# A change to a kernel

A Trainium2 kernel in raw Bass. Each change is traced through the code before it is run; then its result is given, and at the end why.

## The inputs

From the reference program:

~~~python
D_MODEL = 1024
BATCH = 1
SEQ = 256
DEPTH = 2
DEC_BATCH = 1
DEC_SEQ = 64
PAST_LEN = 512
CHUNK = 64
EPS = 1e-6
NEG_INF = -1e30
POOL_WINDOWS = (2, 4, 8, 16)
POOL_GROUPS = 4
POOL_GROUP_DIM = D_MODEL // 8
POOL_WIDTH = POOL_GROUPS * POOL_GROUP_DIM
POOL_HIST = 16 - 1
SWA_HEADS = 8
SWA_KV_HEADS = 2
SWA_HEAD_DIM = 64
SWA_GROUP = SWA_HEADS // SWA_KV_HEADS
SWA_WIDTH = SWA_HEADS * SWA_HEAD_DIM
SWA_KV_WIDTH = SWA_KV_HEADS * SWA_HEAD_DIM
WINDOW = 128
WINDOW_CHUNKS = WINDOW // CHUNK
BAND = WINDOW + CHUNK
NUM_BUCKETS = 32
MAX_DISTANCE = 128
MLA_HEADS = 8
MLA_NOPE_DIM = 64
MLA_ROPE_DIM = 32
MLA_QK_DIM = MLA_NOPE_DIM + MLA_ROPE_DIM
MLA_V_DIM = 64
MLA_Q_LORA = 384
MLA_KV_LORA = 256
MLA_WIDTH = MLA_HEADS * MLA_V_DIM
ROPE_THETA = 10000.0
Q_BLOCK = 128
N_BRANCH = 3
D_FF = -(-8 * D_MODEL // (3 * 256)) * 256
OFF_SWA_Q = POOL_WIDTH
OFF_SWA_K = OFF_SWA_Q + SWA_WIDTH
OFF_SWA_V = OFF_SWA_K + SWA_KV_WIDTH
OFF_MLA_Q = OFF_SWA_V + SWA_KV_WIDTH
~~~

The reference program's inputs, by name, type and shape:

~~~text
x_prompt: float32 [1, 256, 1024]
x_sample: float32 [1, 64, 1024]
cache_mla_latent: float32 [2, 1, 512, 256]
cache_mla_krope: float32 [2, 1, 512, 32]
cache_swa_k: float32 [2, 1, 128, 2, 64]
cache_swa_v: float32 [2, 1, 128, 2, 64]
state_pool: float32 [2, 1, 15, 512]
rel_bias: float32 [32, 8]
norm_mix: float32 [2, 1024]
w_in: float32 [2, 1024, 5024]
pool_w: float32 [2, 4, 128, 128]
pool_scale: float32 [2, 512]
swa_q_norm: float32 [2, 64]
swa_k_norm: float32 [2, 64]
swa_sink: float32 [2, 8]
mla_q_norm: float32 [2, 384]
mla_w_qup: float32 [2, 384, 768]
mla_kv_norm: float32 [2, 256]
mla_w_kvup: float32 [2, 256, 1024]
mla_qk_q_norm: float32 [2, 96]
mla_qk_k_norm: float32 [2, 96]
w_branch_pool: float32 [2, 512, 1024]
w_branch_swa: float32 [2, 512, 1024]
w_branch_mla: float32 [2, 512, 1024]
w_out: float32 [2, 1024, 1024]
norm_ffn: float32 [2, 1024]
w_gate_up: float32 [2, 1024, 5632]
w_down: float32 [2, 2816, 1024]
~~~

## The kernel

This version passes the check below. Parts that the changes do not touch are left out, as marked.

~~~python
import math
from contextlib import ExitStack
import concourse.bass as bass
import numpy as np
from concourse import mybir
F32 = mybir.dt.float32
F32R = mybir.dt.float32r
ALU = mybir.AluOpType
ACT = mybir.ActivationFunctionType
AX = mybir.AxisListType
ds = bass.ds
DEPTH, D, SEQ, DEC, PAST = 2, 1024, 256, 64, 512
T = SEQ + DEC
KC = D // 128
DFF = 2816
FC = DFF // 128
EPS = 1e-6
CHUNK, WINDOW, BAND = 64, 128, 192
MH, QK, NOPE, ROPE = 8, 96, 64, 32
NKEY = SEQ + DEC + PAST
KP = NKEY // 2
SK = (DEC + PAST) // 2
KB = -(-NKEY // 128)
POOLS = (2, 4, 8, 16)
HIST = 15
FULLW = HIST + SEQ + HIST + DEC
MSCALE = 1.0 / math.sqrt(QK)
U_KVK, U_KVV, U_KV, U_KR, U_QL, U_POOL, U_SK, U_SV, U_SQ, U_PW, U_QUP, U_GATE, U_MERGE, U_OUT, U_FFN, U_DOWN = (
    0, 1, 2, 4, 5, 8, 12, 13, 14, 18, 19, 22, 46, 58, 66, 110)
NU = 132
RING = 4
LEAD = 3
EARLY = 6
WARM = 4
T_KV, T_KR, T_QL, T_POOL, T_SK, T_SV, T_SQ, T_TV, T_PY, T_Q, T_ATT, T_MERGE, T_FFN = (
    0, 2, 3, 6, 10, 11, 12, 16, 18, 22, 30, 71, 87)
NT = 131
ITEMS, SW_ITEMS = 9, 5
BR_GATES = 12
def gate_unit(g):
    return U_GATE + (g if g < BR_GATES else BR_GATES + 3 * (g - BR_GATES))
def branch_unit(b, r):
    return U_GATE + BR_GATES + 3 * r + 1 + b
def gate_tile(g):
    if g < BR_GATES:
        return T_ATT + g + (0 if g < 2 else (g - 2) // 2)
    return T_ATT + BR_GATES + SW_ITEMS + 6 * (g - BR_GATES)
def branch_tile(b, m):
    return T_ATT + BR_GATES + SW_ITEMS + 6 * (m // 2) + 1 + 2 * b + m % 2
def item_tile(i):
    return T_ATT + (4 + 3 * i if i < SW_ITEMS else BR_GATES + SW_ITEMS + 6 * (i - SW_ITEMS) + 5)
N_KV, N_Q, N_SWK, NNORM = 0, 1, 2, 3
NSTAT = NNORM + 2
C_MIX, C_FFN, C_PS, C_SWQ, C_SWK, C_MQ, C_MKV, C_GQ, C_GK, C_SINK, NPAR = 0, 8, 16, 20, 21, 22, 25, 27, 28, 29, 33
K_ONES, K_BLK, K_ID, K_TAB, K_COR, K_EPS, K_ROW, K_NEG, NCST = 0, 128, 256, 384, 704, 768, 770, 898, 962
CACHED = 4
KEY0 = (320, 448, 576, 704, 0, 128, 192)
VSLOT = (3, 4, 5, 6, 0, 1, 2)
HALF = 64
def fresh(kb):
    return slice(0 if kb < KB - 1 else HALF, 128)
def stored(u):
    l, r = divmod(u, NU)
    return l * NU + (r + 6 if r < 2 else r - 2 if r < 8 else r)
VBLK = (0, 64, 128, 256, 320)
PCHUNK = ((1, 256, 0), (0, 192, 640), (0, 0, 768), (1, 0, 1024))
TURNED = (0, 640, 768, 1024, 896, 1152)
SWA = [(0, 64, 0, 0, None), (0, 128, 0, 0, None), (0, 192, 0, 1, 0), (64, 192, 1, 2, 1), (256, 192, 3, 4, 2)]
# ... lines 69 to 122 left out
        self.swq_root = sem("swq_root")
# ... lines 124 to 146 left out
        self.pt_full = sem("pt_full")
        self.pt_copied = sem("pt_copied")
        self.pt_copied_act = sem("pt_copied_act")
# ... lines 150 to 170 left out
def trunk(nc, w_all, x_in, par_in, cst_in, rb_in, oh_in, lat_in, kr_in, swk_in, swv_in, hist_in,
          y_out, lat_out, kr_out, k_out, v_out, pool_out, scratch):
    base = [(nc.sbuf_base + 63) // 64 * 64]
    def at(name, shape, dt, offset):
        return nc.alloc_sbuf_tensor_at(name, shape, dt, offset=offset)
    def size(shape):
        return int(np.prod(shape[1:])) * 4
    def sb(name, shape, dt=F32):
        t = at(name, shape, dt, base[0])
        base[0] += (size(shape) + 31) // 32 * 32
        return t
    X = sb("X", [128, KC, T])
    AH = sb("AH", [128, KC, T], F32R)
    AL = sb("AL", [128, KC, T], F32R)
    raw = sb("raw", [128, RING, 1024])
    rW = base[0]
    WH = sb("WH", [128, RING, 1024], F32R)
    WF = at("WF", [128, KC, 64], F32, rW + U_KR % RING * 4096)
    WL = sb("WL", [128, RING, 1024], F32R)
# ... lines 190 to 196 left out
    rw = sb("rw", [128, 20])
# ... lines 198 to 202 left out
    SQ = at("SQ", [128, 4, T], F32, r0)
# ... lines 204 to 207 left out
    V = sb("V", [128, 7, 512])
    rQ = base[0]
    Q = sb("Q", [QK, MH, T])
# ... lines 211 to 224 left out
    BH = at("BH", [128, KC, T], F32R, r1)
    BL = at("BL", [128, KC, T], F32R, r1 + KC * T * 4)
# ... lines 227 to 232 left out
    G = sb("G", [128, 16, T])
# ... lines 234 to 236 left out
    PTs = sb("PTs", [128, 512])
# ... lines 238 to 249 left out
    WKH = at("WKH", [128, 2, 1024], F32R, o)
    WKL = at("WKL", [128, 2, 1024], F32R, o + 8192)
# ... lines 252 to 276 left out
    psum = nc.alloc_psum_tensor("psum", [128, 8, 512], F32)
    s = Signals(nc.alloc_semaphore)
    raw_ready = [nc.alloc_semaphore(f"raw_ready{i}") for i in range(RING)]
    DVE_STEPS, POOL_STEPS = 41, 11
    def tbank(t):
        return 4 + t % 4
    def kbank(kb):
        return 4 + 2 * (kb % 2)
    def sbank(idx):
        return (2, 2, 2, 3, 0)[idx]
    def home(u):
        r = u % NU
        return (WKH[:, r, :], WKL[:, r, :]) if r < U_KV else (WH[:, u % RING, :], WL[:, u % RING, :])
    def col(c, l, rows=slice(0, 128), n=1):
        return par[rows, ds(l * NPAR + c, n)]
# ... lines 292 to 325 left out
    def even_bank(i):
        return 3 if i < SW_ITEMS - 1 else tbank(item_tile(i) + 1)
    def window_out(i, tp):
        b = tbank(item_tile(i))
        out = psum[:, b, tp * 128:tp * 128 + 128] if SWA[i][4] is None else psum[:, (even_bank(i), b)[tp], 0:128]
        return out.rearrange("p (h q) -> p h q", h=2)
# ... lines 332 to 392 left out
    def _(pe):
        mm = nc.tensor.matmul
        def products(out, slot, c0, cols, high, low, first, last):
            mm(out, WH[:, slot, c0:c0 + cols], high, start=first, stop=False)
            mm(out, WH[:, slot, c0:c0 + cols], low, start=False, stop=False)
            return mm(out, WL[:, slot, c0:c0 + cols], high, start=False, stop=last)
        def open_tile(l, t):
            if t in (T_KR, T_QL):
                pe.wait_ge(s.v_ready if t % 2 else s.kn_ready, l * KB + CACHED)
            elif T_POOL <= t < T_POOL + 4:
                pe.wait_ge(s.v_ready if t % 2 else s.kn_ready, l * KB + KB - (1 if t < T_POOL + 2 else 0))
            elif t >= 4:
                pe.wait_ge(s.tile_free, l * NT + t - 3)
        def dense(l, u, t, between=None):
            open_tile(l, t)
            pe.wait_ge(s.split_ready, l * NU + u + 1)
            out = psum[:, tbank(t), 0:T]
            for k in range(KC):
                if k == KC // 2 and between is not None:
                    between()
                last = products(out, u % RING, k * 128, 128, AH[:, k, :], AL[:, k, :], k == 0, k == KC - 1)
            last.then_inc(s.tile_full, 1)
        def latent_sum(l):
            b = stat_bank(l, N_KV + 1)
            pe.wait_ge(s.sq_kv, l + 1)
            for m in range(2):
                last = mm(psum[:, b, 0:T], ones, SQ[:, m, :], start=m == 0, stop=m == 1)
            last.then_inc(s.stat_full, 1)
# ... lines 421 to 437 left out
        def stat_bank(l, idx):
            if idx >= 4:
                pe.wait_ge(s.std_ready, l * NSTAT + idx - 3)
            return sbank(idx)
        def stat_one(l, n, sem, value, mat, rows, sq, width):
            b = stat_bank(l, n + 1)
            pe.wait_ge(sem, value)
            mm(psum[0:rows, b, 0:width], mat, sq, start=True, stop=True).then_inc(s.stat_full, 1)
        def stat_mix(l, which):
            b = stat_bank(l, 0 if which == 0 else NSTAT - 1)
            pe.wait_ge(s.cst_in, 32)
            pe.wait_ge(s.sq_used, 16 * l + 8 * which + 8)
            mm(psum[:, b, 0:T], ones, ssum[:], start=True, stop=True).then_inc(s.stat_full, 1)
        def turn_rope(l, part):
            if part == 0:
                pe.wait_ge(s.id_in, 16)
                pe.wait_ge(s.cache_kr, 16 * l + 16)
            else:
                pe.wait_ge(s.kr_ready, l + 1)
            for kb in ((0, 1, 2, 3), (4, 5, 6))[part]:
                last = nc.tensor.transpose(psum[:, 3, kb * ROPE:(kb + 1) * ROPE],
                                           krT[64:96, KEY0[kb]:KEY0[kb] + 128], ident[64:96, 64:96])
            last.then_inc(s.kr_turned, 1)
        def rope_columns(l):
            open_tile(l, T_KR)
            pe.wait_ge(s.split_ready, l * NU + U_KR + 1)
            for k in range(KC):
                half = slice(k % 2 * 64, k % 2 * 64 + 64)
                last = mm(psum[half, tbank(T_KR), 0:T], WF[:, k, :], X[:, k, :], start=k < 2, stop=k >= KC - 2)
            last.then_inc(s.tile_full, 1)
# ... lines 468 to 544 left out
            def sample():
                for j in range(2):
                    for hq in range(2):
                        h = 2 * (i - 5) + hq
                        last = mm(psum[hq * 64:hq * 64 + 64, 2 + j, 0:SK], Q[0:QK, h, SEQ:T],
                                  Kt[0:QK, h, SEQ + j * SK:SEQ + (j + 1) * SK], start=True, stop=True)
                return last
            def prompt():
                for b, (bank, c0, _) in enumerate(PCHUNK):
                    nk = (b + 1) * CHUNK
                    for hq in range(2):
                        h = 2 * (i - 5) + hq
                        last = mm(psum[hq * 64:hq * 64 + 64, bank, c0:c0 + nk], Q[0:QK, h, b * CHUNK:b * CHUNK + CHUNK],
                                  Kt[0:QK, h, 0:nk], start=True, stop=True)
                return last
# ... lines 560 to 568 left out
        def turn(l, i):
            if i == 0:
                pe.wait_ge(s.mq_root, l + 1)
            pe.wait_ge(s.p_norm, l * ITEMS + i + 1)
            tr = nc.tensor.transpose
            if i < 5:
                second = SWA[i][4]
                for t in range(4):
                    k0 = 64 if second is not None and t % 2 else 0
                    last = tr(psum[:, 2, t * 128:t * 128 + 128], Ps[:, t, k0:k0 + 128], ident)
                if second is not None:
# ... lines 580 to 583 left out
            else:
                for b, c0 in enumerate(TURNED):
                    tr(psum[:, b // 3, b % 3 * 128:b % 3 * 128 + 128], Pm[:, c0:c0 + 128], ident)
                for kk in range(4):
                    last = tr(psum[:, 2, kk * 128:kk * 128 + 128], Pm[:, 128 + kk * 128:256 + kk * 128], ident)
            last.then_inc(s.pt_full, 1)
        def values(l, i):
            t = item_tile(i)
            open_tile(l, t)
            pe.wait_ge(s.pt_copied, l * ITEMS + i + 1)
            b = tbank(t)
            if i == 0:
                pe.wait_ge(s.tile_free, l * NT + T_TV + 2)
            if i == SW_ITEMS - 1:
                pe.wait_ge(s.tile_free, l * NT + t - 2)
            if i < 5:
                first, second = SWA[i][2:4], SWA[i][4]
                dims = [slice(kv * 64, kv * 64 + 64) for kv in range(2)]
                if second is None:
                    for kv in range(2):
                        last = mm(psum[dims[kv], b, 0:256], Vs[:, first[0], dims[kv]], PTs[:, kv * 256:kv * 256 + 256],
                                  start=True, stop=True)
                else:
                    pe.wait_ge(s.pt_copied_act, 7 * l + i - 1)
                    for tp in range(2):
                        rows = slice(tp * 64, tp * 64 + 64)
                        for kv in range(2):
                            mm(psum[dims[kv], (even_bank(i), b)[tp], 0:128], V2[rows, second, dims[kv]],
                               P2[rows, kv * 128:kv * 128 + 128], start=True, stop=False)
                    for tp in range(2):
                        for kv in range(2):
                            c = (2 * kv + tp) * 128
                            last = mm(psum[dims[kv], (even_bank(i), b)[tp], 0:128], Vs[:, first[tp], dims[kv]],
                                      PTs[:, c:c + 128], start=False, stop=True)
            else:
                pe.wait_ge(s.pt_copied_act, 7 * l + i - 1)
                if i == SW_ITEMS:
                    pe.wait_ge(s.pad_rows, l + 1)
                rows = [slice(0, 64), slice(64, 128)]
                cols = [slice((2 * (i - 5) + hq) * 64, (2 * (i - 5) + hq) * 64 + 64) for hq in range(2)]
                pt = PTm[:, 0:768].rearrange("k (c q) -> k c q", c=6)
                for hq in range(2):
                    mm(psum[rows[hq], b, 0:64], V[0:64, 0, cols[hq]], pt[0:64, 0, rows[hq]], start=True, stop=True)
                for hq in range(2):
                    mm(psum[rows[hq], b, 64:256], V[:, 0, cols[hq]], pt[:, 1:4, rows[hq]], start=True, stop=False)
                for hq in range(2):
                    mm(psum[rows[hq], b, 128:256], V[:, 1, cols[hq]], pt[:, 4:6, rows[hq]], start=False, stop=True)
                for kk in range(5):
                    for hq in range(2):
                        c = 768 + kk * 128 + hq * 64
                        p = PTm[:, c:c + 64] if kk < 4 else pt[:, 0, rows[hq]]
                        last = mm(psum[rows[hq], b, SEQ:T], V[:, (3, 4, 5, 6, 2)[kk], cols[hq]], p,
                                  start=kk == 0, stop=kk == 4)
            last.then_inc(s.tile_full, 1)
        def gate(l, g):
            if g == BR_GATES:
                pe.wait_ge(s.tile_free, l * NT + item_tile(SW_ITEMS - 1) + 1)
            dense(l, gate_unit(g), gate_tile(g))
        def branch(l, u, t, yh, yl, k0):
            pe.wait_ge(s.split_ready, l * NU + u + 1)
            for m2 in range(2):
                open_tile(l, t + m2)
                for k in range(4):
                    last = products(psum[:, tbank(t + m2), 0:T], u % RING, (4 * m2 + k) * 128, 128,
                                    yh[:, k0 + k, :], yl[:, k0 + k, :], k == 0, k == 3)
                last.then_inc(s.tile_full, 1)
        def ffn_pair(l, j, q0):
            for q in (q0, q0 + 1):
                t = T_FFN + q
                pe.wait_ge(s.tile_free, l * NT + j * 4 + (t - 3))
                pe.wait_ge(s.split_ready, l * NU + j * 4 + (U_FFN + q + 1))
                slot = (U_FFN + q) % RING
                for k in range(KC):
                    last = products(psum[:, tbank(t), 0:T], slot, k * 128, 128, AH[:, k, :], AL[:, k, :],
                                    k == 0, k == KC - 1)
                last.then_inc(s.tile_full, 1)
# ... lines 660 to 662 left out
        for l in range(DEPTH):
# ... lines 664 to 756 left out
            for r in range(4):
# ... lines 758 to 760 left out
                if r == 0:
                    pe.wait_ge(s.tile_free, l * NT + item_tile(ITEMS - 1) + 1)
                branch(l, u0 + 2, t0 + 2, yAH, yAL, 4)
            two_dense(l, U_OUT, (0, 1), BH, BL, s.m_ready, 8 * l, s.wo_full)
# ... lines 765 to 797 left out
    def _(act):
        A = nc.scalar.activation
        def high(l, u):
            act.wait_ge(raw_ready[u % RING], (l * (NU // RING) + u // RING + 1) * 16)
            if u >= RING + U_KV and not NU <= u < NU + U_KV:
                act.wait_ge(*used(l, u - RING))
            nc.scalar.copy(home(u)[0], raw[:, u % RING, :]).then_inc(s.high_ready, 2 if u == U_QL else 1)
        def rope_half(l):
            act.wait_ge(s.tile_full, l * NT + T_KR + 1)
            nc.scalar.copy(krt[64:128, 1, :], psum[0:64, tbank(T_KR), 0:T]).then_inc(s.kr_half, 1)
        def cached_first(l):
            lat = lat_in[ds(l, 1)].rearrange("a p c n -> (a p) c n")
            act.dma_start(ckv[:, :, T:T + 128], lat[:, :, 0:128]).then_inc(s.cache_lat[0], 16)
            act.dma_start(krT[64:96, T:NKEY], kr_in[ds(l, 1)].rearrange("a p n -> (a p) n")).then_inc(s.cache_kr, 16)
        def cached_rest(l):
            lat = lat_in[ds(l, 1)].rearrange("a p c n -> (a p) c n")
            act.dma_start(ckv[:, :, T + 128:NKEY], lat[:, :, 128:PAST]).then_inc(s.cache_lat[1], 16)
        def cached_high(l, part):
            keys = (slice(T, T + 128), slice(T + 128, NKEY))[part]
            act.wait_ge(s.cache_lat[part], 16 * l + 16)
            nc.scalar.copy(ckvH[:, :, keys], ckv[:, :, keys]).then_inc(s.ckv_cache_high, 1)
        def norm_chunk(l, which, k, high=True, square=True):
            if high:
                act.wait_ge(s.x_ready, 16 * l + 8 * which + k + 1)
                A(AH[:, k, :], X[:, k, :], ACT.Copy, scale=col((C_MIX, C_FFN)[which] + k, l)).then_inc(s.h_high, 1)
            if square:
                if k >= 4:
                    act.wait_ge(s.sq_used, 16 * l + 8 * which + k - 3)
                A(SQ[:, k % 4, :], X[:, k, :], ACT.Square).then_inc(s.sq_ready, 1)
        def window_query(l, t):
            act.wait_ge(s.tile_free, l * NT + T_SQ + t + 1)
            A(sqw[:, t // 2, :, t % 2 * 64:t % 2 * 64 + 64], qsr[:, t, :].rearrange("p (c q) -> p c q", c=5), ACT.Square) \
                .then_inc(s.sq_swq, 1)
            A(qw[:, t // 2, :, t % 2 * 64:t % 2 * 64 + 64], qsr[:, t, :].rearrange("p (c q) -> p c q", c=5), ACT.Copy,
              scale=col(C_SWQ, l)).then_inc(s.qz_ready, 1)
        def root(l, n, rows, width, count, e=eps):
            idx = n + 1
            act.wait_ge(s.stat_full, l * NSTAT + idx + 1)
            if n == 0:
                act.wait_ge(s.rstd_ready, 2 * l + 1)
            if n >= 2:
                act.wait_ge(s.stat_applied, l * NNORM + n - 1)
            A(stdk[0:rows, n % 2, 0:width], psum[0:rows, sbank(idx), 0:width], ACT.Sqrt, scale=1.0 / count,
              bias=e[0:rows]).then_inc(s.std_ready, 1)
        def rope_rows(l, part):
            b0, b1 = ((0, CACHED), (CACHED, KB))[part]
            act.wait_ge(s.kr_turned, 2 * l + part + 1)
            src = psum[:, 3, b0 * ROPE:b1 * ROPE].rearrange("p (b d) -> p b d", b=b1 - b0)
            nc.scalar.copy(krn[:, b0:b1, :], src).then_inc(s.kr_rows, 1)
            A(krs[:, b0:b1, :], src, ACT.Square).then_inc(s.kr_square, 1)
        def key_square(l, kb):
            act.wait_ge(s.kn_full, l * KB + kb + 1)
            if kb >= 2:
                act.wait_ge(s.k_ssq, l * KB + kb - 1)
            A(sqn[:, kb % 2, :], psum[:, kbank(kb), :], ACT.Square).then_inc(s.k_square, 1)
        def value_copy(l, kb):
            rows = fresh(kb)
            act.wait_ge(s.v_full, l * KB + kb + 1)
            nc.scalar.copy(V[rows, VSLOT[kb], :], psum[rows, kbank(kb) + 1, :]).then_inc(s.v_ready, 1)
        def key_root(l, kb):
            if kb in (0, CACHED):
                act.wait_ge(s.kr_mean, 2 * l + (1 if kb == 0 else 2))
            act.wait_ge(s.k_ssq, l * KB + kb + 1)
            A(rk[:, kb, :], ssq[:, kb, :], ACT.Sqrt, scale=1.0 / QK, bias=krm[:, 1, kb:kb + 1]).then_inc(s.k_std, 1)
        def key_columns(l, kb):
            r0 = fresh(kb).start
            if kb == 0:
                act.wait_ge(s.gains, l + 1)
            act.wait_ge(s.kt_full, 2 * (l * KB + kb) + 1)
            A(Kt[0:QK, 0:4, KEY0[kb] + r0:KEY0[kb] + 128],
              psum[0:QK, 0, :].rearrange("p (h n) -> p h n", h=4)[:, :, r0:128], ACT.Copy,
              scale=kgain[0:QK]).then_inc(s.kt_act, 1)
        def query_sine(l, h):
            act.wait_ge(s.q_turned, 8 * l + h + 1)
            nc.scalar.copy(Q[64:96, h, :], psum[96:128, tbank(T_Q + h), 0:T]).then_inc(s.q_plain, 1)
        def root_stream(l, which):
            idx = 0 if which == 0 else NSTAT - 1
            act.wait_ge(s.stat_full, l * NSTAT + idx + 1)
            A(stdk[:, 0, 0:T], psum[:, sbank(idx), 0:T], ACT.Sqrt, scale=1.0 / D, bias=eps).then_inc(s.std_ready, 1)
        def gate_tanh(l, g):
            act.wait_ge(s.tile_free, l * NT + gate_tile(g) + 1)
            A(G[:, g, :], G[:, g, :], ACT.Tanh, scale=0.5).then_inc(s.gate_ready, 1)
        def softmax_exp(l, i):
            act.wait_ge(s.s_sub, l * ITEMS + i + 1)
            if i < 5:
                nk = SWA[i][1]
                A(small[:, 12:16], small[:, 8:12], ACT.Exp)
                for t in range(4):
                    ins = A(Ps[:, t, 0:nk], Ps[:, t, 0:nk], ACT.Exp, bias=small[:, 4 + t:5 + t],
                            accum_out=small[:, 16 + t:17 + t])
                ins.then_inc(s.p_ready, 1)
                return
            c = 5 * (i - SW_ITEMS)
            for k, (b, c0, p0) in enumerate(PCHUNK):
                n = (k + 1) * CHUNK
                A(Pm[:, p0:p0 + n], psum[:, b, c0:c0 + n], ACT.Exp, scale=rq[:, c + k:c + k + 1],
                  bias=small[:, 24 + k:25 + k], accum_out=small[:, 8 + k:9 + k])
            A(Pm[:, 64:640].rearrange("p (a n) -> p a n", a=2), psum[:, 2:4, 0:SK], ACT.Exp, scale=rq[:, c + 4:c + 5],
              bias=small[:, 28:29], accum_out=small[:, 12:13]).then_inc(s.p_ready, 1)
        def turned(l, i):
            if i < 2:
                return
            act.wait_ge(s.pt_full, l * ITEMS + i + 1)
            if i < SW_ITEMS:
                nc.scalar.copy(P2[:], psum[:, 3, 0:256]).then_inc(s.pt_copied_act, 1)
                return
            nc.scalar.copy(PTm[:, 768:1280], psum[:, 2, :]).then_inc(s.pt_copied_act, 1)
        def branch_high(l, i):
            act.wait_ge(s.tile_full, l * NT + item_tile(i) + 1)
            if i < 5:
                for tp in range(2):
                    ins = nc.scalar.copy(yAH[:, 2 * tp:2 * tp + 2, i * 64:i * 64 + 64], window_out(i, tp))
                ins.then_inc(s.ya_high, 1)
                return
            nc.scalar.copy(yAH[:, i - 1, :], psum[:, tbank(item_tile(i)), 0:T]).then_inc(s.ya_high, 1)
        def ffn_high(l, j, f_off):
            act.wait_ge(s.fp_ready, l * FC + j * 2 + (f_off + 1))
            A(actH[:, ds(j * 2 + f_off, 1), :].rearrange("p a n -> p (a n)"), fp[:, f_off % 2, :], ACT.Copy,
              scale=0.5).then_inc(s.act_high, 1)
        def ffn_pair(l, j, p, first=False):
            for q in (2 * p, 2 * p + 1):
                if first and q == 0:
                    high(l, U_FFN + LEAD)
                    root_stream(l, 1)
                else:
                    u = U_FFN + q + LEAD
                    act.wait_ge(raw_ready[u % RING], (l * (NU // RING) + j + (u // RING + 1)) * 16)
                    act.wait_ge(s.tile_full, l * NT + j * 4 + (T_FFN + q))
                    nc.scalar.copy(WH[:, u % RING, :], raw[:, u % RING, :]).then_inc(s.high_ready, 1)
                if q == 2 * p:
                    if not (first and p == 0):
                        ffn_high(l, j, p - 1)
                    act.wait_ge(s.tile_free, l * NT + j * 4 + (T_FFN + 2 * p + 1))
# ... lines 931 to 936 left out
        for l in range(DEPTH):
# ... lines 938 to 940 left out
            for kb in range(CACHED):
                key_square(l, kb)
                if l == 0 and kb == 0:
                    cached_high(0, 1)
                elif l == 0 and kb < 3:
                    if kb == 2:
                        act.wait_ge(s.x_in[1], 16)
# ... lines 948 to 970 left out
            if l == 0:
# ... lines 972 to 974 left out
                for k in range(4, KC):
                    norm_chunk(l, 0, k, high=False)
                    if k == 5:
                        key_columns(l, CACHED - 1)
                act.wait_ge(s.high_ready, U_KV + 2)
            else:
                key_columns(l, CACHED - 1)
# ... lines 982 to 995 left out
            act.wait_ge(s.stat_applied, l * NNORM + N_KV + 1)
            nc.scalar.copy(ckvH[:, :, 0:T], ckv[:, :, 0:T]).then_inc(s.ckv_high, 1)
            rope_rows(l, 1)
            act.dma_start(lay(lat_out).rearrange("a p c n -> (a p) c n"), ckv[:, :, 0:T]).then_inc(s.out_lat, 16)
# ... lines 1000 to 1017 left out
            for q in range(10):
# ... lines 1019 to 1038 left out
                if q == 1:
                    act.wait_ge(s.stat_applied, l * NNORM + N_Q + 1)
                    nc.scalar.copy(cqH[:], qlr[:]).then_inc(s.cq_high, 1)
                if 4 <= q < 8:
                    act.wait_ge(s.d_ready, 4 * l + q - 3)
                    nc.scalar.copy(dH[:, q - 4, :], tR[:, (q - 4) % 3, :]).then_inc(s.d_high, 1)
                if 6 <= q < 9:
                    window_query(l, q - 6)
            act.wait_ge(s.swq_stat, 2 * l + 2)
            A(rw[:], psum[:, 3, 32:52], ACT.Sqrt, scale=1.0, bias=eps64).then_inc(s.swq_root, 1)
            for g in range(4):
                act.wait_ge(s.tile_full, l * NT + T_PY + g + 1)
# ... lines 1051 to 1137 left out
    def _(dve):
        v = nc.vector
        TT, STT = v.tensor_tensor, v.scalar_tensor_tensor
        step = [0]
        def link(l, ins):
            ins.then_inc(s.dve_step, 1)
            step[0] += 1
            dve.wait_ge(s.dve_step, l * DVE_STEPS + step[0])
        def low(l, u):
            wh, wl = home(u)
            dve.wait_ge(s.high_ready, l * NU + u + 1)
            TT(wl, raw[:, u % RING, :], wh.bitcast(F32), ALU.subtract).then_inc(s.split_ready, 1)
        def cached_low(l, part):
            keys = (slice(T, T + 128), slice(T + 128, NKEY))[part]
            dve.wait_ge(s.ckv_cache_high, 2 * l + part + 1)
            TT(ckvL[:, :, keys], ckv[:, :, keys], ckvH[:, :, keys].bitcast(F32), ALU.subtract).then_inc(s.ckv_ready, 1)
        def full_tile(l, t):
            dve.wait_ge(s.tile_full, l * NT + t + 1)
            return psum[:, tbank(t), :]
        def scaled(l, t, out):
            p = full_tile(l, t)
            TT(out, p[:, 0:T], rstd[:], ALU.mult).then_inc(s.tile_free, 1)
        def norm_low(l, which, k):
            dve.wait_ge(s.h_high, 16 * l + 8 * which + k + 1)
            STT(AL[:, k, :], X[:, k, :], col((C_MIX, C_FFN)[which] + k, l), AH[:, k, :].bitcast(F32),
                ALU.mult, ALU.subtract).then_inc(s.h_ready, 1)
        def stream_rstd(l, which):
            dve.wait_ge(s.std_ready, l * NSTAT + (1 if which == 0 else NSTAT))
            v.reciprocal(rstd[:], stdk[:, 0, 0:T]).then_inc(s.rstd_ready, 1)
            dve.wait_ge(s.rstd_ready, 2 * l + which + 1)
        def recip(l, n, rows, width):
            dve.wait_ge(s.std_ready, l * NSTAT + n + 2)
            r = stdk[0:rows, n % 2, 0:width]
            link(l, v.reciprocal(r, r))
            return r
        def rope_mean(l, part):
            b = (slice(0, CACHED), slice(CACHED, KB))[part]
            dve.wait_ge(s.kr_square, 2 * l + part + 1)
            v.tensor_reduce(krm[:, 0, b], krs[:, b, :], AX.X, ALU.add).then_inc(s.kr_sum, 1)
            dve.wait_ge(s.kr_sum, 2 * l + part + 1)
            v.tensor_scalar(krm[:, 1, b], krm[:, 0, b], 1.0 / QK, EPS, ALU.mult, ALU.add).then_inc(s.kr_mean, 1)
        def key_scale(l, kb):
# ... lines 1180 to 1184 left out
            if l == 0 and kb == 2:
                dve.wait_ge(s.split_ready, U_KV + 1)
                low(l, U_KV + 1)
            dve.wait_ge(s.k_std, l * KB + kb + 1)
            v.reciprocal(rk[:, kb, :], rk[:, kb, :]).then_inc(s.k_recip, 1)
            dve.wait_ge(s.k_recip, l * KB + kb + 1)
            TT(Kn[:, kb % 2, :, 0:NOPE], psum[:, kbank(kb), :].rearrange("p (h d) -> p h d", h=MH),
               rk[:, kb, :, None].to_broadcast([128, MH, NOPE]), ALU.mult).then_inc(s.kn_ready, 1)
        def key_columns(l, kb):
            r0 = fresh(kb).start
            if kb == 0:
                dve.wait_ge(s.gains, l + 1)
            dve.wait_ge(s.kt_full, 2 * (l * KB + kb) + 2)
            v.tensor_scalar(Kt[0:QK, 4:8, KEY0[kb] + r0:KEY0[kb] + 128],
                            psum[0:QK, 1, :].rearrange("p (h n) -> p h n", h=4)[:, :, r0:128],
                            kgain[0:QK], None, ALU.mult).then_inc(s.kt_dve, 1)
        def merged_low(l, m):
            dve.wait_ge(s.m_high, 8 * l + m + 1)
            STT(BL[:, m, :], msum[:, m % 2, :], 0.5, BH[:, m, :].bitcast(F32), ALU.mult, ALU.subtract) \
                .then_inc(s.m_ready, 1)
        def branch_low(l, i):
            t = item_tile(i)
            dve.wait_ge(s.ya_high, l * ITEMS + i + 1)
            if i < 5:
                for tp in range(2):
                    yh, yl = (y[:, 2 * tp:2 * tp + 2, i * 64:i * 64 + 64] for y in (yAH, yAL))
                    ins = TT(yl, window_out(i, tp), yh.bitcast(F32), ALU.subtract)
            else:
                ins = TT(yAL[:, i - 1, :], psum[:, tbank(t), 0:T], yAH[:, i - 1, :].bitcast(F32), ALU.subtract)
            ins.then_inc(s.tile_free, 1)
        def gate_out(l, g):
            p = full_tile(l, gate_tile(g))
            TT(G[:, g, :], p[:, 0:T], rstd[:], ALU.mult).then_inc(s.tile_free, 1)
        def softmax_start(l, i):
            dve.wait_ge(s.s_full, l * ITEMS + i + 1)
            if i < 5:
                nk = SWA[i][1]
                sink = sink2[:]
                P = Ps[:, :, 0:nk]
                for t in range(4):
                    ins = STT(Ps[:, t, 0:nk], psum[:, t // 2, (t % 2) * BAND:(t % 2) * BAND + nk],
                              rw[:, 4 * i + t:4 * i + t + 1], bias[:, t, BAND - nk:BAND], ALU.mult, ALU.add)
                link(l, ins)
                link(l, v.tensor_reduce(small[:, 0:4], P, AX.X, ALU.max))
                link(l, TT(small[:, 24:28], small[:, 0:4], sink, ALU.max))
                v.tensor_scalar(small[:, 4:8], small[:, 24:28], -1.0, None, ALU.mult)
                TT(small[:, 8:12], sink, small[:, 24:28], ALU.subtract).then_inc(s.s_sub, 1)
# ... lines 1232 to 1234 left out
            for k, (b, c0, _) in enumerate(PCHUNK):
                v.tensor_reduce(small[:, k:k + 1], psum[:, b, c0:c0 + (k + 1) * CHUNK], AX.X, ALU.max)
            link(l, v.tensor_reduce(small[:, 4:5], psum[:, 2:4, 0:SK], AX.XY, ALU.max))
            c = 5 * (i - SW_ITEMS)
            STT(small[:, 24:29], small[:, 0:5], -1.0, rq[:, c:c + 5], ALU.mult, ALU.mult).then_inc(s.s_sub, 1)
        def softmax_end(l, i):
            dve.wait_ge(s.p_ready, l * ITEMS + i + 1)
            if i < 5:
                nk = SWA[i][1]
                P = Ps[:, :, 0:nk]
                if nk < 128:
                    v.memset(Ps[:, :, nk:128], 0.0)
                link(l, TT(small[:, 20:24], small[:, 16:20], small[:, 12:16], ALU.add))
                link(l, v.reciprocal(small[:, 20:24], small[:, 20:24]))
                TT(P, P, small[:, 20:24, None].to_broadcast([128, 4, nk]), ALU.mult).then_inc(s.p_norm, 1)
                return
            link(l, v.reciprocal(small[:, 16:21], small[:, 8:13]))
            for k, (p0, n) in enumerate(((0, 64), (640, 128), (768, 192), (1024, 256), (64, 576))):
                ins = v.tensor_scalar(Pm[:, p0:p0 + n], Pm[:, p0:p0 + n], small[:, 16 + k:17 + k], None, ALU.mult)
            ins.then_inc(s.p_norm, 1)
        def turned(l, i):
            dve.wait_ge(s.pt_full, l * ITEMS + i + 1)
            if i < 5:
                ins = v.tensor_copy(PTs[:], psum[:, 2, :])
            else:
                ins = v.tensor_copy(PTm[:, 0:768].rearrange("p (a n) -> p a n", a=2), psum[:, 0:2, 0:384])
            ins.then_inc(s.pt_copied, 1)
        def branch_out(l, b, m):
            p = full_tile(l, branch_tile(b, m))
            dve.wait_ge(s.gate_ready, 24 * l + 8 * b + m + 1)
            G_ = G[:, 8 * b + m, :]
            STT(G_, G_, 1.0, p[:, 0:T], ALU.add, ALU.mult).then_inc(s.tile_free, 1)
        def query_sum(l, h):
            dve.wait_ge(s.q_plain, 8 * l + h + 1)
            TT(Q[64:96, h, :], psum[64:96, tbank(T_Q + h), 0:T], Q[64:96, h, :], ALU.add).then_inc(s.tile_free, 1)
        def ffn_product(l, j, f_off):
            p = f_off % 2
            dve.wait_ge(s.ab_ready, l * FC + j * 2 + (f_off + 1))
            dve.wait_ge(s.th_ready, l * FC + j * 2 + (f_off + 1))
            STT(fp[:, p, :], fth[:, p, :], 1.0, fab[:, p, :], ALU.add, ALU.mult).then_inc(s.fp_ready, 1)
        def ffn_low(l, j, f_off):
            dve.wait_ge(s.fp_ready, l * FC + j * 2 + (f_off + 1))
            dve.wait_ge(s.act_high, l * FC + j * 2 + (f_off + 1))
            STT(actL[:, ds(j * 2 + f_off, 1), :].rearrange("p a n -> p (a n)"), fp[:, f_off % 2, :], 0.5,
                actH[:, ds(j * 2 + f_off, 1), :].rearrange("p a n -> p (a n)").bitcast(F32),
                ALU.mult, ALU.subtract).then_inc(s.act_ready, 1)
        def ffn_pair(l, j, p, first=False):
            before = not (first and p == 0)
            if before:
                ffn_product(l, j, p - 1)
            for q, out in ((2 * p, fa), (2 * p + 1, fb)):
                u = U_FFN + q + LEAD
                dve.wait_ge(s.high_ready, l * NU + j * 4 + (u + 1))
                TT(WL[:, u % RING, :], raw[:, u % RING, :], WH[:, u % RING, :].bitcast(F32), ALU.subtract) \
                    .then_inc(s.split_ready, 1)
                if first and q == 0:
                    stream_rstd(l, 1)
                dve.wait_ge(s.tile_full, l * NT + j * 4 + (T_FFN + q + 1))
                TT(out[:, p, :], psum[:, tbank(T_FFN + q), 0:T], rstd[:], ALU.mult).then_inc(s.tile_free, 1)
                if q == 2 * p and before:
                    ffn_low(l, j, p - 1)
        v.memset(ssum[:], 0.0).then_inc(s.warm_zero, 1)
        v.memset(par[:, DEPTH * NPAR:(DEPTH + 1) * NPAR], 0.0).then_inc(s.x_ready, KC)
        cached_low(0, 0)
        low(0, U_KVK)
        low(0, U_KVV)
        cached_low(0, 1)
        for l in range(DEPTH):
            step[0] = 0
            dve.wait_ge(s.par_in, 16)
            TT(kgain[0:QK], col(C_GK, l, slice(0, QK)), col(C_GQ, l, slice(0, QK)), ALU.mult).then_inc(s.gains, 1)
            for kb in range(CACHED):
                key_scale(l, kb)
                if kb > 0:
                    key_columns(l, kb - 1)
                if l == 0 and kb < 2:
                    norm_low(l, 0, kb)
                elif kb < 2:
                    norm_low(l, 0, 4 + 2 * kb)
                    norm_low(l, 0, 5 + 2 * kb)
                elif kb == 2:
                    if l == 0:
                        norm_low(l, 0, 2)
                        norm_low(l, 0, 3)
                    else:
                        low(l, U_KV + 1)
            if l == 0:
                dve.wait_ge(s.brel_mm, 1)
                v.tensor_copy(brel[:], psum[0:8, 3, 256:512]).then_inc(s.brel_copied, 1)
                for k in range(4, KC):
                    norm_low(l, 0, k)
            key_columns(l, CACHED - 1)
            dve.wait_ge(raw_ready[U_KR % RING], (l * (NU // RING) + U_KR // RING + 1) * 16)
            TT(WF[:], raw[:, U_KR % RING, :].rearrange("p (k c) -> p k c", k=KC)[:, :, 0:64],
               col(C_MIX, l, n=KC)[:, :, None].to_broadcast([128, KC, 64]), ALU.mult).then_inc(s.split_ready, 1)
            low(l, U_QL)
            low(l, U_QL + 1)
            stream_rstd(l, 0)
            scaled(l, T_KV, kvr[:, 0, :])
            scaled(l, T_KV + 1, kvr[:, 1, :])
            low(l, U_QL + 2)
            dve.wait_ge(s.cst_in, 32)
            p = full_tile(l, T_KR)
            dve.wait_ge(s.kr_half, l + 1)
            TT(krt[64:128, 0, :], p[64:128, 0:T], krt[64:128, 1, :], ALU.add).then_inc(s.tile_free, 1)
            dve.wait_ge(s.tile_free, l * NT + T_KR + 1)
            link(l, TT(krt[64:128, 0, :], krt[64:128, 0, :], rstd[64:128], ALU.mult))
            TT(krt[64:96, 1, :], krt[64:96, 0, :], tab[64:96], ALU.mult)
            link(l, TT(krt[64:96, 2, :], krt[96:128, 0, :], tab[96:128], ALU.mult))
            TT(krT[64:96, 0:T], krt[64:96, 1, :], krt[64:96, 2, :], ALU.add).then_inc(s.kr_ready, 1)
            scaled(l, T_QL, qlr[:, 0, :])
# ... lines 1346 to 1350 left out
            TT(ckvL[:, :, 0:T], ckv[:, :, 0:T], ckvH[:, :, 0:T].bitcast(F32), ALU.subtract).then_inc(s.ckv_ready, 1)
            low(l, U_POOL)
            scaled(l, T_QL + 2, qlr[:, 2, :])
            for kb in range(CACHED, KB):
# ... lines 1355 to 1357 left out
            for q in range(10):
# ... lines 1359 to 1372 left out
                if q == 0:
                    key_columns(l, KB - 1)
                    r = recip(l, N_Q, 128, T)
                    for c in range(3):
                        ins = STT(qlr[:, c, :], qlr[:, c, :], col(C_MQ + c, l), r, ALU.mult, ALU.mult)
                    ins.then_inc(s.stat_applied, 1)
                    dve.wait_ge(s.split_ready, l * NU + U_POOL + LEAD + 1)
                if q < 8:
                    low(l, U_POOL + q + 1 + LEAD)
                if 3 <= q < 7:
                    g = q - 3
# ... lines 1384 to 1387 left out
                    for a, b, n in ((HIST, 0, SEQ), (2 * HIST + SEQ, SEQ, DEC)):
                        ins = STT(tR[:, g % 3, b:b + n], ws[:, a:a + n], 1.0 / POOLS[g], full[:, g, a:a + n],
                                  ALU.mult, ALU.subtract)
                    ins.then_inc(s.d_ready, 1)
                if q == 5:
                    v.memset(V[0:HALF, VSLOT[KB - 1], :], 0.0).then_inc(s.pad_rows, 1)
                if q == 1:
                    dve.wait_ge(s.cq_high, l + 1)
                    TT(cqL[:], qlr[:], cqH[:].bitcast(F32), ALU.subtract).then_inc(s.cq_ready, 3)
                if 5 <= q < 9:
                    g = q - 5
                    dve.wait_ge(s.d_high, 4 * l + g + 1)
                    TT(dL[:, g, :], tR[:, g % 3, :], dH[:, g, :].bitcast(F32), ALU.subtract).then_inc(s.d_low, 1)
                if q == 8:
                    recip(l, N_SWK, 128, T)
            for half in range(2):
                p = full_tile(l, T_TV + half)
                if half == 0:
                    v.tensor_copy(Vs[:, 0:3, :], p[:, 0:384].rearrange("p (e c) -> p e c", e=3))
                    v.tensor_copy(V2[0:64, 0:2, :], p[64:128, 128:384].rearrange("p (e c) -> p e c", e=2))
                    v.tensor_copy(V2[64:128, 0:2, :], p[0:64, 0:256].rearrange("p (e c) -> p e c", e=2)) \
                        .then_inc(s.tile_free, 1)
                else:
                    v.tensor_copy(Vs[:, 3:5, :], p[:, 0:256].rearrange("p (e c) -> p e c", e=2))
                    v.tensor_copy(V2[0:64, 2, :], p[64:128, 128:256])
                    v.tensor_copy(V2[64:128, 2, :], p[0:64, 0:128]).then_inc(s.tile_free, 1)
            dve.wait_ge(s.swq_root, l + 1)
            link(l, v.reciprocal(rw[:], rw[:]))
            for g in range(4):
                dve.wait_ge(s.yp_high, 4 * l + g + 1)
                STT(yPL[:, g, :], psum[:, tbank(T_PY + g), 0:T], col(C_PS + g, l), yPH[:, g, :].bitcast(F32),
                    ALU.mult, ALU.subtract).then_inc(s.tile_free, 1)
            STT(kT[:, 0:SEQ], kT[:, 0:SEQ], col(C_SWK, l), stdk[:, 0, 0:SEQ], ALU.mult, ALU.mult)
            STT(kT[:, 384:448], kT[:, 384:448], col(C_SWK, l), stdk[:, 0, SEQ:T], ALU.mult, ALU.mult) \
                .then_inc(s.stat_applied, 1)
            for h in range(MH):
                p = full_tile(l, T_Q + h)
                TT(p[64:128, 0:T], p[64:128, 0:T], tab[64:128], ALU.mult).then_inc(s.q_turned, 1)
                if h > 0:
                    query_sum(l, h - 1)
            query_sum(l, MH - 1)
            for h in range(2):
                for kv in range(2):
                    v.tensor_copy(sink2[h * 64:h * 64 + 64, 2 * kv:2 * kv + 2],
                                  col(C_SINK + h, l, slice(kv * 64, kv * 64 + 64), 3)[:, 0:3:2])
            dve.wait_ge(s.out_rest, 5 * 16 * (l + 1))
            gate_out(l, 0)
            gate_out(l, 1)
            dve.wait_ge(s.mq_root, l + 1)
            link(l, v.reciprocal(rq[:], rq[:]))
            link(l, v.tensor_scalar(rq[:], rq[:], MSCALE, None, ALU.mult))
            dve.wait_ge(s.bias_in, 128)
            softmax_start(l, 0)
# ... lines 1441 to 1460 left out
            for r in range(4):
                u0, t0 = U_MERGE + 3 * r, T_MERGE + 4 * r
                for q in range(2):
                    low(l, u0 + q + LEAD)
                    scaled(l, t0 + q, gm[:, q, :])
                    if r > 0:
# ... lines 1467 to 1502 left out
    def _(pool):
        g_ = nc.gpsimd
        step = [0]
        def link(l, ins):
            ins.then_inc(s.pool_step, 1)
            step[0] += 1
            pool.wait_ge(s.pool_step, l * POOL_STEPS + step[0])
        def sum_squares(l, which, k0=1, k1=KC):
            c = 16 * l + 8 * which
            for k in range(k0, k1):
                pool.wait_ge(s.sq_ready, c + k + 1)
                if k == 1:
                    g_.tensor_tensor(ssum[:], SQ[:, 0, :], SQ[:, 1, :], ALU.add).then_inc(s.sq_used, 2)
                else:
                    pool.wait_ge(s.sq_used, c + k)
                    g_.tensor_tensor(ssum[:], ssum[:], SQ[:, k % 4, :], ALU.add).then_inc(s.sq_used, 1)
        def high(l, u):
            pool.wait_ge(raw_ready[u % RING], (l * (NU // RING) + u // RING + 1) * 16)
            pool.wait_ge(s.high_ready, l * NU + u)
            g_.tensor_copy(WH[:, u % RING, :], raw[:, u % RING, :]).then_inc(s.high_ready, 1)
        def low(l, u):
            pool.wait_ge(s.high_ready, l * NU + u + 1)
            g_.tensor_tensor(WL[:, u % RING, :], raw[:, u % RING, :], WH[:, u % RING, :].bitcast(F32), ALU.subtract) \
                .then_inc(s.split_ready, 1)
        def ab(l, j, p):
            pool.wait_ge(s.tile_free, l * NT + j * 4 + (T_FFN + 2 * p + 2))
            g_.tensor_tensor(fab[:, p, :], fa[:, p, :], fb[:, p, :], ALU.mult).then_inc(s.ab_ready, 1)
        def sum_query_squares(l):
            pool.wait_ge(s.sq_q, l + 1)
            link(l, g_.tensor_tensor(SQ[:, 0, :], SQ[:, 0, :], SQ[:, 1, :], ALU.add))
            g_.tensor_tensor(SQ[:, 0, :], SQ[:, 0, :], SQ[:, 2, :], ALU.add).then_inc(s.q_sum, 1)
        def rope_keys(l, kb):
            if kb in (0, CACHED):
                pool.wait_ge(s.kr_rows, 2 * l + (1 if kb == 0 else 2))
            if kb >= 2:
                pool.wait_ge(s.kt_full, 2 * (l * KB + kb) - 2)
            pool.wait_ge(s.k_recip, l * KB + kb + 1)
            g_.tensor_tensor(Kn[:, kb % 2, :, NOPE:QK], krn[:, kb:kb + 1, :].to_broadcast([128, MH, ROPE]),
                             rk[:, kb, :, None].to_broadcast([128, MH, ROPE]), ALU.mult).then_inc(s.kn_rope, 1)
        for l in range(DEPTH):
# ... lines 1543 to 1545 left out
            for kb in range(CACHED):
                rope_keys(l, kb)
                if l == 0 and kb == 0:
                    pool.wait_ge(s.split_ready, U_KV)
                    low(l, U_KV)
                elif l == 0 and kb == 1:
# ... lines 1552 to 1610 left out
def kernel(x_prompt, x_sample, cache_mla_latent, cache_mla_krope, cache_swa_k, cache_swa_v,
# ... lines 1612 to 1617 left out
    def tiles(w):
        k, m = w.shape
        return w.reshape(k // 128, 128, m // 128, 128).transpose(2, 0, 1, 3)
    def units(ts):
        n = -(-len(ts) // 8)
        out = np.zeros((8 * n, 128, 128), np.float32)
        out[:len(ts)] = ts
        return out.reshape(n, 8, 128, 128).transpose(0, 2, 1, 3).reshape(n, 128, 1024)
    def by_m(w):
        return units(tiles(w).reshape(-1, 128, 128))
# ... lines 1628 to 1659 left out
    def cols(g):
        return a32(g).reshape(-1, 128).T
    par = np.zeros((128, DEPTH, NPAR), np.float32)
    for l in range(DEPTH):
# ... lines 1664 to 1666 left out
        par[:, l, C_SWQ] = np.tile(a32(swa_q_norm[l]), 2)
        par[:, l, C_SWK] = np.tile(a32(swa_k_norm[l]), 2)
# ... lines 1669 to 1715 left out
    args = [nc.dram_tensor(k, a.shape, F32, kind="ExternalInput").ap() for k, a in arrays.items()]
    args += [nc.dram_tensor(k, shape, F32, kind="ExternalOutput").ap() for k, shape in outs.items()]
    args.append(nc.dram_tensor("scratch", (8, 64 * 257), F32, kind="Internal").ap())
# ... lines 1719 to 1730 left out
~~~

## The check

Each version is built for the chip and then run in the instruction-level simulator with its race detector on. The run must end, and the outputs must be finite and agree with the reference within bounds. A version can fail by a data race, a semaphore race, a deadlock, NaN or inf, wrong values, a read of memory that it has not written, or a refusal by the build. The simulator fills memory that was never written with NaN and refuses most reads of bytes that still belong to an earlier tile. The race detector takes semaphore waits and drains, with what follows from them, as order. Queue order serves between TensorE's matmuls and transposes, except in the row-tile case below; on another engine it does not order a compute instruction's write after an earlier compute instruction's read, whatever the distance. It also counts as data races, when nothing orders them, two engines on one PSUM bank and 32-partition quadrant, reads included; two matmuls from different row tiles of one tiling mode into one bank and quadrant; and two Pool instructions in which different Q7 cores both read or both write the same 16 partitions, the cores being counted from each operand's start partition. A wait on an engine's compute instruction covers its earlier compute instructions. Most reads of SBUF or PSUM bytes last written under another tensor's name are refused, padding included.

## Change 1, to the kernel above

~~~diff
--- before.py
+++ after.py
@@ -600,11 +600,12 @@
                 first, second = SWA[i][2:4], SWA[i][4]
                 dims = [slice(kv * 64, kv * 64 + 64) for kv in range(2)]
                 if second is None:
+                    pe.wait_ge(s.pt_copied_act, ITEMS * l + i + 1)
                     for kv in range(2):
                         last = mm(psum[dims[kv], b, 0:256], Vs[:, first[0], dims[kv]], PTs[:, kv * 256:kv * 256 + 256],
                                   start=True, stop=True)
                 else:
-                    pe.wait_ge(s.pt_copied_act, 7 * l + i - 1)
+                    pe.wait_ge(s.pt_copied_act, ITEMS * l + i + 1)
                     for tp in range(2):
                         rows = slice(tp * 64, tp * 64 + 64)
                         for kv in range(2):
@@ -616,7 +617,7 @@
                             last = mm(psum[dims[kv], (even_bank(i), b)[tp], 0:128], Vs[:, first[tp], dims[kv]],
                                       PTs[:, c:c + 128], start=False, stop=True)
             else:
-                pe.wait_ge(s.pt_copied_act, 7 * l + i - 1)
+                pe.wait_ge(s.pt_copied_act, ITEMS * l + i + 1)
                 if i == SW_ITEMS:
                     pe.wait_ge(s.pad_rows, l + 1)
                 rows = [slice(0, 64), slice(64, 128)]
@@ -895,9 +896,10 @@
             A(Pm[:, 64:640].rearrange("p (a n) -> p a n", a=2), psum[:, 2:4, 0:SK], ACT.Exp, scale=rq[:, c + 4:c + 5],
               bias=small[:, 28:29], accum_out=small[:, 12:13]).then_inc(s.p_ready, 1)
         def turned(l, i):
+            act.wait_ge(s.pt_full, l * ITEMS + i + 1)
             if i < 2:
+                nc.scalar.copy(PTs[:, 256:512], psum[:, 2, 256:512]).then_inc(s.pt_copied_act, 1)
                 return
-            act.wait_ge(s.pt_full, l * ITEMS + i + 1)
             if i < SW_ITEMS:
                 nc.scalar.copy(P2[:], psum[:, 3, 0:256]).then_inc(s.pt_copied_act, 1)
                 return
@@ -1255,7 +1257,8 @@
         def turned(l, i):
             dve.wait_ge(s.pt_full, l * ITEMS + i + 1)
             if i < 5:
-                ins = v.tensor_copy(PTs[:], psum[:, 2, :])
+                n = 256 if i < 2 else 512
+                ins = v.tensor_copy(PTs[:, 0:n], psum[:, 2, 0:n])
             else:
                 ins = v.tensor_copy(PTm[:, 0:768].rearrange("p (a n) -> p a n", a=2), psum[:, 0:2, 0:384])
             ins.then_inc(s.pt_copied, 1)
@@ -1309,15 +1312,14 @@
                     key_columns(l, kb - 1)
                 if l == 0 and kb < 2:
                     norm_low(l, 0, kb)
-                elif kb < 2:
-                    norm_low(l, 0, 4 + 2 * kb)
-                    norm_low(l, 0, 5 + 2 * kb)
+                elif l == 0 and kb == 2:
+                    norm_low(l, 0, 2)
+                    norm_low(l, 0, 3)
                 elif kb == 2:
-                    if l == 0:
-                        norm_low(l, 0, 2)
-                        norm_low(l, 0, 3)
-                    else:
-                        low(l, U_KV + 1)
+                    low(l, U_KV + 1)
+                elif l > 0 and kb in (0, 3):
+                    norm_low(l, 0, 4 + 2 * (kb // 3))
+                    norm_low(l, 0, 5 + 2 * (kb // 3))
             if l == 0:
                 dve.wait_ge(s.brel_mm, 1)
                 v.tensor_copy(brel[:], psum[0:8, 3, 256:512]).then_inc(s.brel_copied, 1)
@@ -1411,12 +1413,12 @@
                     v.tensor_copy(Vs[:, 3:5, :], p[:, 0:256].rearrange("p (e c) -> p e c", e=2))
                     v.tensor_copy(V2[0:64, 2, :], p[64:128, 128:256])
                     v.tensor_copy(V2[64:128, 2, :], p[0:64, 0:128]).then_inc(s.tile_free, 1)
-            dve.wait_ge(s.swq_root, l + 1)
-            link(l, v.reciprocal(rw[:], rw[:]))
             for g in range(4):
                 dve.wait_ge(s.yp_high, 4 * l + g + 1)
                 STT(yPL[:, g, :], psum[:, tbank(T_PY + g), 0:T], col(C_PS + g, l), yPH[:, g, :].bitcast(F32),
                     ALU.mult, ALU.subtract).then_inc(s.tile_free, 1)
+            dve.wait_ge(s.swq_root, l + 1)
+            link(l, v.reciprocal(rw[:], rw[:]))
             STT(kT[:, 0:SEQ], kT[:, 0:SEQ], col(C_SWK, l), stdk[:, 0, 0:SEQ], ALU.mult, ALU.mult)
             STT(kT[:, 384:448], kT[:, 384:448], col(C_SWK, l), stdk[:, 0, SEQ:T], ALU.mult, ALU.mult) \
                 .then_inc(s.stat_applied, 1)
~~~

### Trace

1. Hunks in the diff's order.
- `values`: the `second is None` path gains `pe.wait_ge(s.pt_copied_act, ITEMS * l + i + 1)`. The two other paths change their count from `7 * l + i - 1` to `ITEMS * l + i + 1`.
- ACT `turned`: the `pt_full` wait moves above the `i < 2` test. Items 0 and 1 now copy `psum[:, 2, 256:512]` into `PTs[:, 256:512]` and increment `pt_copied_act`.
- DVE `turned`: for `i < 2` the copy narrows to columns 0:256 of bank 2 and of PTs.
- DVE key loop: in layer 1, `norm_low` chunks 6 and 7 move from kb 1 to kb 3. The branches are regrouped.
- DVE after T_TV: the `swq_root` wait and the linked reciprocal of `rw` move below the four yPL operations.

2. Counts of `pt_copied_act`. Before the change ACT incremented for items 2 to 8, seven per layer, so item 2 of layer 0 waited for 1 and item 8 for 7.
Now every call of `turned` increments, nine per layer. Layer 0 item 0 waits for 1, item 4 for 5 and item 8 for 9. Layer 1 item 0 waits for 10 and item 8 for 18. ITEMS is 9, so each threshold is met by that item's own copy. All increments come from ACT, in order, so a wait cannot be met by a different producer. The call sites of ACT `turned` are in left-out lines. The removed early `return` for `i < 2` makes sense only if they cover items 0 and 1, but that is not printed. The counts hold on that reading.

3. Data coverage of PTs for items 0 and 1. The four transposes in `turn` write `psum[:, 2, t * 128:t * 128 + 128]` for t = 0..3, that is columns 0 to 511 of bank 2. DVE takes 0:256 and ACT takes 256:512, so both halves reach PTs.
The matmuls with kv = 0 read PTs 0:256 and those with kv = 1 read 256:512. PE waits for `pt_copied` and for `pt_copied_act` before both. No column is missing, and the two writers touch disjoint SBUF bytes. The operands are legal: ScalarE may read fp32 from PSUM and write SBUF, and both halves are F32 under the name PTs.

4. Can the two copies of item 0 touch bank 2 together? DVE does:
`dve.wait_ge(s.pt_full, l * ITEMS + i + 1)`
`ins = v.tensor_copy(PTs[:, 0:n], psum[:, 2, 0:n])`
ACT does:
`act.wait_ge(s.pt_full, l * ITEMS + i + 1)`
`nc.scalar.copy(PTs[:, 256:512], psum[:, 2, 256:512])`
For l = 0, i = 0 both wait for `pt_full` at 1, which PE's last transpose supplies. Both then read bank 2 on partitions 0 to 127, hence all four quadrants. The columns are disjoint (bytes 0 to 1023 and 1024 to 2047 of the partition's bank), but the bank is one 2 KiB unit.
The Trainium skill's PSUM page says that a ScalarE read with a VectorE read on one bank and quadrant raises a collision, disjoint columns included, and that the guard must be by bank and quadrant. The check counts this too, reads included.

5. Does anything order them? An order would need ACT to wait, directly or through another engine, for something DVE increments after its copy, or the reverse. DVE's copy increments `pt_copied`; the only printed waiter is PE in `values`. ACT's copy increments `pt_copied_act`; again only PE in `values` waits. PE stands after both copies and so separates neither from the other. Inside the two functions the sole wait is `pt_full`. The softmax loops that call them are left out (lines 1051 to 1137 and 1441 to 1460), so an incidental wait through a gate tile's `tile_free` cannot be excluded from the print, though neither function holds one.

6. Do the other items share the fault? Item 2 (`SWA[2][4]` is None): DVE reads bank 2, ACT reads bank 3. Items 3 and 4: the same banks 2 and 3. Items 5 to 8: DVE reads banks 0 and 1 (`psum[:, 0:2, 0:384]`), ACT reads bank 2. In all of these the engines have separate banks. Only items 0 and 1 put two engines on one bank, twice per layer. Item 1 of layer 1 waits on both sides for `pt_full` at 11, with the same unguarded pair.

7. Reuse of PTs by ACT. The write for item 1 must follow PE's reads in `values(l, 0)`. ACT waits for `pt_full` of item 1, and a wait on a PE instruction covers PE's earlier ones, so it holds if PE issues `values(l, 0)` before `turn(l, 1)`. That sequence is left out. DVE's copy rests on the same wait, so the ACT half has the same protection.

8. The `norm_low` regrouping. Layer 0: kb 0 and 1 take chunks 0 and 1, kb 2 takes 2 and 3, and the later loop takes 4 to 7, as before. Layer 1: kb 0 gives chunks 4 and 5 (`4 + 2 * 0`), kb 2 gives `low(l, U_KV + 1)`, and kb 3 gives chunks 6 and 7 (`4 + 2 * 1`). At kb 1 nothing runs. All chunks are still produced once and in increasing order, so the `h_ready` total is unchanged.
Could the delay close a cycle? Chunks 6 and 7 now follow `key_scale(1, 3)` and `key_columns(1, 2)`. Those need key tiles made from ckv, not from AL in the printed code. PE's layer order is left out, so the absence of a cycle is likely but not shown.

9. The moved `rw` reciprocal. ACT issues the `swq_root` increment before its loop over T_PY tiles, so DVE's earlier `yp_high` waits cannot be starved by the move. The number of `link` calls is unchanged, and each link waits on its own completion, so `DVE_STEPS` remains right. The reciprocal still precedes `softmax_start(l, 0)`, which reads `rw`. The yPL operations touch neither `rw` nor the wait's bank. Nothing breaks here.

10. Weighing. The counts, coverage, operands and the two DVE reorderings hold as far as printed. The bank 2 reads of items 0 and 1 by ScalarE and VectorE, released by one semaphore value and ordered by no printed line, form a PSUM bank conflict. It is met first at item 0 of layer 0. The possible cycle of step 8 is only a weak possibility and ranks below it. The forecast is a data race.

Verdict before the run: it fails with a data race (chance of passing: 4 in 100).

### Result

The version failed with a data race.

~~~text
PsumBankConflict: PSUM bank conflict (core 0): Activation READ(psum) and the earlier DVE READ(psum) both use PSUM bank 2, partitions 0-31, and nothing orders them: the earlier instruction is DVE instruction #164 and engine Activation is only synchronized with DVE instructions through #161.
Prior Instruction I-8346 : DVE TensorCopy wait:S[pt_full]>=1 out=[dt.float32@PTs_97_set:[[512, 128], [1, 256]]] in=[dt.float32@psum_set+1024:[[4096, 128], [1, 256]]]  update:S[pt_copied]++1
Current Instruction I-6813 : ACT TensorCopy wait:S[pt_full]>=1 out=[dt.float32@PTs_97_set+256:[[512, 128], [1, 256]]] in=[dt.float32@psum_set+1280:[[4096, 128], [1, 256]]]  update:S[pt_copied_act]++1
~~~

## Trying a fix

Step 4 found it: DVE #164 (offset 1024) and the Activation copy (1280) both read bank 2 after `pt_full` reaches 1; Activation knows DVE only through #161. Items 0 and 1 need separate banks. Bank 3, already item 2's second source, keeps the copies independent.

~~~diff
--- before.py
+++ after.py
@@ -576,5 +576,6 @@
                 for t in range(4):
                     k0 = 64 if second is not None and t % 2 else 0
-                    last = tr(psum[:, 2, t * 128:t * 128 + 128], Ps[:, t, k0:k0 + 128], ident)
+                    bank, c0 = (2 + t // 2, t % 2 * 128) if second is None else (2, t * 128)
+                    last = tr(psum[:, bank, c0:c0 + 128], Ps[:, t, k0:k0 + 128], ident)
                 if second is not None:
                     flat = Ps[:].rearrange("p t k -> p (t k)")
@@ -899,5 +900,5 @@
             act.wait_ge(s.pt_full, l * ITEMS + i + 1)
             if i < 2:
-                nc.scalar.copy(PTs[:, 256:512], psum[:, 2, 256:512]).then_inc(s.pt_copied_act, 1)
+                nc.scalar.copy(PTs[:, 256:512], psum[:, 3, 0:256]).then_inc(s.pt_copied_act, 1)
                 return
             if i < SW_ITEMS:
~~~

For items 0 and 1, DVE now reads bank 2 and Activation bank 3, with both PTs halves complete and every count unchanged. The risk is an earlier use of bank 3: its statistics read signals `swq_root`, likely before the `mq_root` that PE awaits. PE's wait for both copies in `values` likely protects the next transposes. The left-out instruction orders are the remaining doubt, so a pass is likely. Chance of passing: 88 in 100.

The patched version passed the check.

The run confirms that separate banks close the conflict for items 0 and 1 and that nine `pt_copied_act` increments per layer work; it was not run on a chip. The patch cures the fault, adds no wait, keeps both copies independent and gives up no part of the change. Separate banks were not the only cure: a wait that puts one copy after the other would also order the two reads. That bank 3 is free by then was a guess at left-out lines, which the run bears out.

## Why change 1 failed

The deciding rule is the check's: two engines on one PSUM bank and 32-partition quadrant need an order between them, reads included. The Trainium skill's PSUM page gives the same unit, bank and quadrant. Before the change, DVE alone copied bank 2 for items 0 and 1, because ACT's `turned` returned at once for them.

On a chip the fault would matter if the copies overlap: the PSUM page reports a hardware error and mostly wrong data for colliding ScalarE and VectorE reads, disjoint columns included (this kernel was not run on a chip).

The trace in hindsight. The forecast was right. Steps 4 and 5 decided it.

Step 6 is false in "Item 2 (`SWA[2][4]` is None)": the entry is 0, so item 2 takes the second-part path. Its bank finding still holds, since ACT reads bank 3 and DVE bank 2. Step 2 is also inexact in "The removed early `return`": the `return` for `i < 2` stays, and the change only puts the `pt_full` wait and a copy before it.

Steps 2, 5, 7 and 8 leaned on left-out lines. The message settles two doubts: ACT's `turned` is called for item 0, and no incidental wait orders the pair. The patched version keeps the counts of step 2, ACT's reuse of PTs in step 7, the moved `norm_low` calls and the moved `rw` reciprocal. It passed, so the counts are met, PTs is reused without a race, and step 8's possible cycle did not occur in the simulator.

To carry over. When one PSUM evacuation is split between ScalarE and VectorE, check whether both halves lie in the same bank and quadrant, and, if they do, whether waits order one read after the other, directly or through another engine; disjoint columns and a shared start semaphore give no protection.
